# Gated linear attention with convolution, then a 32-expert top-4 mixture layer

A Trainium2 kernel in raw Bass, and a series of changes to it. Each change is traced through the code, then its result is given.

The kernel mixes 256 tokens with gated linear attention and a short convolution, adds the output projection to `xs`, normalises and routes each token to four of 32 experts, then runs the experts in items of 64 slots. SP streams weight chunks into an eleven-slot ring: `s_slot` counts arrivals by 16 per DMA, and `s_used` counts chunks that PE has consumed. PE makes all matrix products and transposes in eight PSUM banks, ScalarE and VectorE evacuate them, and Pool makes masks and index tables. The engines are ordered by hand-placed semaphores alone, and many SBUF tensors lie over others that are dead by then. Experts with more than one block of tokens get extra items in a dynamic loop whose end is read from `n_items`.

## The inputs

The reference program's inputs, by name, type and shape:

~~~text
x: float32 [1, 256, 1024]
norm_mix_g: float32 [1, 1024]
w_in: float32 [1, 1024, 3088]
conv_w: float32 [1, 3, 512]
w_gk_up: float32 [1, 16, 256]
b_gk_up: float32 [1, 256]
gla_norm_g: float32 [1, 128]
w_out: float32 [1, 1024, 1024]
norm_ffn_g: float32 [1, 1024]
w_router: float32 [1, 1024, 32]
b_router: float32 [1, 32]
w_gate_up: float32 [1, 32, 1024, 2048]
b_gate_up: float32 [1, 32, 2048]
w_down: float32 [1, 32, 1024, 1024]
b_down: float32 [1, 32, 1024]
norm_final_g: float32 [1024]
~~~

## The kernel

This version passes the check below. Parts that the changes do not touch are left out, as marked.

~~~python
import numpy as np
import concourse.bass as bass
from concourse import mybir
from contextlib import ExitStack
P = 128
D = 1024
T = 256
TT = T // P
KT = D // P
CONV = 512
CT = CONV // P
TAPS = 3
HEADS = 4
DK = 64
DV = 128
PAIRS = HEADS // 2
CH = 64
NCH = T // CH
RANK = 16
NORMALIZER = 16.0
E = 32
TOP = 4
F = 1024
LIMIT = 7.0
ALPHA = 1.702
EPS = 1e-5
SLOTS = 64
BLOCKS = T // SLOTS
EXTRA = T * TOP // SLOTS
TABLE = E + 2 * EXTRA
SPLITS = P // E
assert SPLITS == 4
COL_BGK, COL_GLA, COL_CONV, COL_FFN, COL_MIX = 0, 2, 3, 3 + TAPS * CT, 3 + TAPS * CT + KT
NCOLS = COL_MIX + KT
CHUNK = 4096
SLOT_BYTES = 4 * CHUNK
RING = 11
BIG = 3.0e38
MIX_CHUNKS = 8
MIX_SLOTS = 6
QK, VV, GG, UU, CC, BB, WO = range(7)
ITEM_CHUNKS = 6
HALF = 512
ORDER = (2, 3, 4, 5, 6, 7, 8, 9, 0, 1, 10)
LOADED_BEFORE = (2, 2, 1, 1, 1, 1, 0, 0, 0, 0, 0)
LAST = (E - 1) * ITEM_CHUNKS
SPARE = [ORDER[(LAST + ITEM_CHUNKS + j) % RING] for j in range(RING - ITEM_CHUNKS)]
LOW = 16928
KEPT = 32192
assert LOW + KEPT + RING * SLOT_BYTES <= 229344
def mix_slot(m):
    return m % MIX_SLOTS
def expert_slot(it, j):
    g = it * ITEM_CHUNKS + j if isinstance(it, int) else LAST + j
    return ORDER[g % RING]
def expert_loaded(it, j):
    g = it * ITEM_CHUNKS + j if isinstance(it, int) else LAST + j
    n = LOADED_BEFORE[ORDER[g % RING]] + g // RING + 1
    return 16 * n if isinstance(it, int) else (it + (n - (E - 1))) * 16
def build(nc, x, cols_in, w_in, w_gk_down, w_gk_up, w_out, w_router, b_router, w_gate_up, b_gate_up, w_down, b_down, norm_final_g, out):
    f32 = mybir.dt.float32
    f32r = mybir.dt.float32r
    i32 = mybir.dt.int32
    ALU = mybir.AluOpType
    ACT = mybir.ActivationFunctionType
    AX = mybir.AxisListType
    ds = bass.ds
    x_v = x[0].rearrange("(t p) d -> p t d", p=P)
    out_v = out[0].rearrange("(t p) d -> p t d", p=P)
    ctx = ExitStack()
    with ctx:
        def sem(name):
            return ctx.enter_context(nc.semaphore(name))
        def at(name, shape, offset, dt=f32):
            return nc.alloc_sbuf_tensor_at(name, shape, dt, offset=LOW + offset)
        def row(names, offset, limit):
            made = []
            for name, shape, dt in names:
                made.append(at(name, shape, offset, dt))
                offset += -(-4 * int(np.prod(shape[1:])) // 32) * 32
            assert offset <= limit, (names[0][0], offset, limit)
            return made
        def slot_at(i):
            return KEPT + i * SLOT_BYTES
        ring = [at(f"ring{i}", [P, CHUNK], slot_at(i)) for i in range(RING)]
        xs = at("x_sb", [P, TT, D], 0)
        y_t = at("y_t", [P, KT, T], 8192)
        gu_sb, x_t, p_row, p_gate = row((("gu_sb", [P, 2, HALF], f32), ("x_t", [P, KT, SLOTS], f32),
                                         ("p_row", [P, TT, SLOTS], f32), ("p_gate", [P, TT, P], f32)), 8192, 16384)
        x_row = at("x_row", [P, HALF], 8192)
        z = at("z", [P, HALF], 8192 + 2048)
        gates4 = at("gates4", [P, TT, SPLITS, E], 8192 + 2048)
        gates_t = at("gates_t", [P, TT, P], 8192 + 3072)
        act, gu_b = row((("act", [P, F // P, SLOTS], f32), ("gu_b", [P, 2, 4, SLOTS], f32)), 16384, 20480)
        bdn = at("bdn", [P, HALF], 16384)
        (p_t, g_lim, u_lim, g_sig, bias_t, ident, ones, before, slot1, gates, rank1, chosen, table, table_f,
         cols, ss, ss3, rest, root, var, lnv, rstd, tmp2, eps_c, one_c, n_items, cnt, more, block_c, boff_c, exp_c, place, extra1,
         hot, n_f) = row((
             ("p_t", [P, T], f32), ("g_lim", [P, 4, SLOTS], f32), ("u_lim", [P, 4, SLOTS], f32),
             ("g_sig", [P, 4, SLOTS], f32), ("bias_t", [P, 2, F // P, E], f32), ("ident", [P, P], f32),
             ("ones", [P, P], f32), ("before", [P, P], f32), ("slot1", [P, P], f32), ("gates", [P, TT, E], f32),
             ("rank1", [P, TT, E], f32), ("chosen", [P, TT, E], f32), ("table", [1, 2 * TABLE], i32),
             ("table_f", [1, 2 * TABLE], f32), ("cols", [P, NCOLS], f32), ("ss", [P, TT], f32),
             ("ss3", [P, 3], f32), ("rest", [P, 2], f32), ("root", [P, TT], f32), ("var", [P, TT], f32), ("lnv", [P, TT], f32), ("rstd", [P, TT], f32), ("tmp2", [P, TT], f32),
             ("eps_c", [P, 1], f32), ("one_c", [P, 1], f32), ("n_items", [1, 2], i32), ("cnt", [E, 1], f32),
             ("more", [E, BLOCKS - 1], f32), ("block_c", [E, BLOCKS - 1], f32), ("boff_c", [E, BLOCKS - 1], f32),
             ("exp_c", [E, 1], f32), ("place", [E, BLOCKS - 1], f32), ("extra1", [E, EXTRA], f32),
             ("hot", [E, BLOCKS - 1, EXTRA], f32), ("n_f", [1, BLOCKS - 1], f32)), 20480, KEPT)
        gk, la, lb, e_neg, e_rem, k_rem, reset, wgk, gkl = row((
            ("gk", [P, PAIRS, T], f32), ("la", [P, PAIRS, T], f32), ("lb", [P, PAIRS, T], f32),
            ("e_neg", [P, PAIRS, T], f32), ("e_rem", [P, PAIRS, T], f32), ("k_rem", [P, PAIRS, T], f32),
            ("reset", [P, PAIRS * NCH, CH], f32), ("wgk", [P, KT, RANK], f32), ("gkl", [RANK, T], f32)),
            slot_at(6), slot_at(7))
        qk, k_dec, q_dec, e_pos, k_row, wgu = row((
            ("qk", [P, 2, PAIRS, T], f32), ("k_dec", [P, PAIRS, 2, T], f32), ("q_dec", [P, PAIRS, T], f32),
            ("e_pos", [P, PAIRS, T], f32), ("k_row", [P, TT, PAIRS * P], f32), ("wgu", [RANK, PAIRS, P], f32)),
            slot_at(7), slot_at(8))
        o_r = qk[:, :, :, :].rearrange("p a b t -> p (a b) t")
        o_sq = k_dec[:, :, :, :].rearrange("p a b t -> p (a b) t")
        v_row, state, sc = row((
            ("v_row", [P, TT, HEADS * DV], f32), ("state", [P, NCH - 1, PAIRS, 2, DV], f32),
            ("sc", [P, TT, HEADS, P], f32)), slot_at(8), slot_at(9))
        g_t, sil, conv, u_t = row((
            ("g_t", [P, HEADS, T], f32), ("sil", [P, HEADS, T], f32), ("conv", [P, CT, T], f32),
            ("u_t", [P, CT, T], f32)), slot_at(9), slot_at(10))
        h_row = at("h_row", [P, TT, D], slot_at(9))
        h_t, u_pad, wr, wr_g, br_bc, lg, left, ex, lmax, four, ngt = row((
            ("h_t", [P, KT, T], f32), ("u_pad", [P, CT, T + TAPS - 1], f32), ("wr", [P, KT, E], f32),
            ("wr_g", [P, KT, E], f32), ("br_bc", [P, E], f32), ("lg", [P, TT, E], f32), ("left", [P, TT, E], f32),
            ("ex", [P, TT, E], f32), ("lmax", [P, TT, 8], f32), ("four", [P, TT, 8], f32),
            ("ngt", [P, TT], f32)), slot_at(10), slot_at(11))
        y_out = at("y_out", [P, TT, D], slot_at(SPARE[0]))
        g_bc = at("g_bc", [P, D], slot_at(SPARE[0]) + 8192)
        slot1x = at("slot1x", [P, BLOCKS, P], slot_at(SPARE[0]) + 12288)
        bank = [ctx.enter_context(nc.psum_tensor(f"bank{i}", [P, 512], f32)) for i in range(8)]
        y_ps = [[bank[4 + 2 * t + n] for n in range(2)] for t in range(TT)]
# ... lines 137 to 195 left out
        s_mixed = sem("router_space_free")
        s_p0 = sem("first_p_row_ready")
        s_p = sem("p_row_ready")
        s_xg = sem("x_gathered")
# ... lines 200 to 208 left out
        s_ul = sem("up_limited")
        s_um = sem("up_times_gate")
        s_sig = sem("sigmoid_ready")
        s_av = sem("activation_ready")
        s_dn = sem("down_ready")
        s_z = sem("z_ready")
        s_y = sem("item_added")
        s_x3 = sem("x3_ready")
        s_fin = sem("out_ready")
        s_slot1x = sem("slot_table_ready")
        s_out = sem("out_stored")
        s_dve = sem("dve_step")
        s_pool = sem("pool_step")
        PROJ = [(QK, 0), (QK, 1), ("gk", 0), (VV, 0), (VV, 1), (GG, 0), (GG, 1),
                (UU, 0), (UU, 1), (CC, 0), (CC, 1), (BB, 0), (BB, 1)]
        OUT_BANK = (5, 6, 1, 2, 7)
        TURN_BANK = ((0, 3), (0, 6))
        def two_tiles(n):
            return bank[n % 4][:, :].rearrange("p (a t) -> p a t", a=2)
        def chunk_view(c, k):
            return ring[mix_slot(c)][:, :].rearrange("p (k n) -> p k n", k=k)
        def weights(it, j):
            return ring[expert_slot(it, j)][:, :].rearrange("p (k a n) -> p k a n", k=4, a=2)
        block = ctx.enter_context(nc.Block())
        @block.sync
        def _(sp):
            for t in range(TT):
                sp.dma_start(xs[:, t, :], x_v[:, t, :]).then_inc(s_x[t], 16)
            for c in range(MIX_CHUNKS):
                if c >= MIX_SLOTS:
                    sp.wait_ge(s_used, c - MIX_SLOTS + 1)
                src = w_in[c] if c < WO else w_out[c - WO]
                sp.dma_start(ring[mix_slot(c)][:, :], src).then_inc(s_slot[mix_slot(c)], 16)
            def load(it, j, e):
                if isinstance(e, int):
                    src = w_gate_up[e, j] if j < 4 else w_down[e, j - 4]
                else:
                    src = (w_gate_up[ds(e, 1), j] if j < 4 else w_down[ds(e, 1), j - 4]).rearrange("e p n -> p (e n)")
                sp.dma_start(ring[expert_slot(it, j)][:, :], src).then_inc(s_slot[expert_slot(it, j)], 16)
            for it in range(E):
                for j in range(ITEM_CHUNKS):
                    g = it * ITEM_CHUNKS + j
                    if g < 4:
                        sp.wait_ge(s_used, 2 + g + 1)
# ... lines 253 to 269 left out
                    else:
                        sp.wait_ge(s_used, MIX_CHUNKS + g - RING + 1)
                    load(it, j, it)
                    if it == 8 and j == 0:
                        sp.wait_ge(s_items, 1)
                        n = sp.value_load(n_items[0:1, 0:1], min_val=E, max_val=E + EXTRA)
            sp.wait_ge(s_used, MIX_CHUNKS + LAST + ITEM_CHUNKS - RING + 1)
            sp.dma_start(g_bc[:, :], norm_final_g.rearrange("(a d) -> a d", a=1).partition_broadcast(P)[:, 0, :]).then_inc(s_gfin, 16)
            with sp.If(n > E):
                with sp.Fori(E, n) as it:
                    sp.wait_ge(s_table, 1)
                    e = sp.value_load(table[0:1, ds(it, 1)], min_val=0, max_val=E - 1)
                    for j in range(ITEM_CHUNKS):
                        sp.wait_ge(s_used, it * ITEM_CHUNKS + (MIX_CHUNKS + j + 1 - ITEM_CHUNKS))
                        load(it, j, e)
            for t in range(TT):
# ... lines 286 to 289 left out
        def _(pool):
            steps = [0]
            def link(ins):
                steps[0] += 1
                ins.then_inc(s_pool, 1)
                pool.wait_ge(s_pool, steps[0])
# ... lines 296 to 321 left out
            pool.iota(table_f[:, 0:E], pattern=[[1, E]], base=0,
                      channel_multiplier=0, allow_small_or_imprecise_dtypes=True).then_inc(s_const, 1)
            for t in range(TT):
                pool.wait_ge(s_sck, 2 * (t + 1))
                pool.affine_select(out=sc[:, t, :, :], in_=sc[:, t, :, :], compare_op=ALU.is_ge, fill=0.0,
                                   base=0, pattern=[[0, HEADS], [1, P]], channel_multiplier=-1).then_inc(s_mask, 1)
            pool.wait_ge(s_used, MIX_CHUNKS + LAST + ITEM_CHUNKS - RING + 1)
            pool.iota(slot1x[:, :, :], pattern=[[SLOTS, BLOCKS], [0, 2], [1, SLOTS]], base=1,
                      channel_multiplier=0, allow_small_or_imprecise_dtypes=True).then_inc(s_slot1x, 1)
        @block.scalar
        def _(act_e):
# ... lines 333 to 337 left out
            def square_sum(t, junk):
                act_e.activation(junk, xs[:, t, :], ACT.Square, accum_out=ss[:, t:t + 1]).then_inc(s_ss, 1)
            roots = [0]
            def rsqrt(t, total, plus):
                roots[0] += 1
                c = slice(t, t + 1)
                act_e.activation(lnv[:, c], total, ACT.Ln, scale=1.0 / D, bias=plus).then_inc(s_lv, 1)
                act_e.wait_ge(s_lv, roots[0])
                act_e.activation(root[:, c], lnv[:, c], ACT.Exp, scale=-0.5).then_inc(s_rs, 1)
# ... lines 347 to 359 left out
            act_e.dma_start(wr[:, :, :], w_router.rearrange("p (k n) -> p k n", k=KT)).then_inc(s_late, 16)
            act_e.dma_start(br_bc[:, :], b_router.partition_broadcast(P)[:, 0, :]).then_inc(s_late, 16)
            act_e.dma_start(bias_t[:, :, :, :], b_gate_up.rearrange("p (a f e) -> p a f e", a=2, f=F // P)).then_inc(s_bias, 16)
            for i in range(SPLITS):
# ... lines 364 to 409 left out
            def keep_x2(n, t, k0, k1, dst_bank):
                act_e.wait_ge(s_tr, 4 + n + 1)
                c0 = k0 % 4 * P
                act_e.copy(h_t[:, k0:k1, t * P:(t + 1) * P],
                           dst_bank[:, c0:c0 + (k1 - k0) * P].rearrange("p (a t) -> p a t", t=P)).then_inc(s_trA, 1)
            def square_part(i, c0, c1, junk):
                act_e.wait_ge(s_x2, 2 + i + 1)
                act_e.activation(junk, xs[:, 1, c0:c1], ACT.Square, accum_out=ss3[:, i:i + 1]).then_inc(s_ss, 1)
            act_e.wait_ge(s_x2, 2)
            square_sum(0, h_t[:, :, P:T])
            act_e.wait_ge(s_ss, TT + 1)
            rsqrt(0, ss[:, 0:1], eps_c[:, 0:1])
            keep_x2(0, 0, 0, 4, bank[0])
            keep_x2(1, 0, 4, 8, bank[3])
            square_part(0, 0, 512, h_t[:, 4:8, P:T])
            keep_x2(2, 1, 0, 4, bank[0])
            square_part(1, 512, 768, p_t[:, :])
            keep_x2(3, 1, 4, 6, bank[6])
            square_part(2, 768, 1024, p_t[:, :])
            act_e.wait_ge(s_rest, 1)
            act_e.wait_ge(s_ss, TT + 4)
            rsqrt(1, ss3[:, 2:3], rest[:, 0:1])
            act_e.wait_ge(s_lgk, 1)
            act_e.activation(ex[:, :, :], ex[:, :, :], ACT.Exp).then_inc(s_le, 1)
            act_e.preload_act_table_set("sigmoid_and_others")
            def keep_gathered(it):
                act_e.wait_ge(s_xg, it + 1)
                act_e.copy(x_row[:, :], bank[3][:, :]).then_inc(s_xr, 1)
            def evacuate(it, following):
                def keep_gate_up(h):
                    act_e.wait_ge(s_used, it * ITEM_CHUNKS + (MIX_CHUNKS + 2 * h + 2))
                    act_e.copy(gu_sb[:, h, :], bank[h][:, :]).then_inc(s_guk, 1)
                def sigmoid(h):
                    act_e.wait_ge(s_gl, it * 2 + (h + 1))
                    act_e.activation(g_sig[:, :, :], g_lim[:, :, :], ACT.Sigmoid, scale=ALPHA).then_inc(s_sig, 1)
                act_e.wait_ge(s_pt, it + 1)
                act_e.copy(p_t[:, :], bank[3][:, 0:T]).then_inc(s_ptk, 1)
                keep_gate_up(0)
                sigmoid(0)
# ... lines 449 to 457 left out
            for it in range(E):
                if it == 2:
                    act_e.wait_ge(s_items, 1)
                    n = act_e.value_load(n_items[0:1, 0:1], min_val=E, max_val=E + EXTRA)
                evacuate(it, it + 1 if it + 1 < E else None)
            with act_e.If(n > E):
# ... lines 464 to 473 left out
        def _(dve):
            steps = [0]
            def link(ins):
                steps[0] += 1
                ins.then_inc(s_dve, 1)
                dve.wait_ge(s_dve, steps[0])
            made = [0]
            def rstd_of(t, total, plus):
                c = slice(t, t + 1)
                dve.tensor_scalar(var[:, c], total, -0.5 / D, plus, ALU.mult, ALU.add).then_inc(s_rstd, 1)
                dve.wait_ge(s_rs, made[0] // 3 + 1)
                dve.wait_ge(s_rstd, made[0] + 1)
                dve.scalar_tensor_tensor(out=tmp2[:, c], in0=root[:, c], scalar=root[:, c], in1=var[:, c],
                                         op0=ALU.mult, op1=ALU.mult).then_inc(s_rstd, 1)
                dve.wait_ge(s_rstd, made[0] + 2)
                dve.scalar_tensor_tensor(out=rstd[:, c], in0=tmp2[:, c], scalar=1.5, in1=root[:, c],
                                         op0=ALU.add, op1=ALU.mult).then_inc(s_rstd, 1)
                dve.wait_ge(s_rstd, made[0] + 3)
                made[0] += 3
            for t in range(TT):
# ... lines 494 to 532 left out
            def keep_scores(t):
                dve.wait_ge(s_sc, t + 1)
                src = bank[5 + t][:, :].rearrange("p (h c) -> p h c", h=HEADS)
                for a in range(2):
                    r = slice(CH * a, CH * (a + 1))
                    dve.tensor_copy(sc[r, t, :, r], src[r, :, r]).then_inc(s_sck, 1)
# ... lines 539 to 582 left out
            for i in range(2):
                r = slice(2 * i, 2 * i + 2)
                dve.wait_ge(s_pj, 12 + i)
                dve.tensor_tensor(y_t[:, r, :], two_tiles(11 + i), conv[:, r, :], ALU.mult).then_inc(s_yconv, 1)
            dve.wait_ge(s_late, 16 * 2)
            dve.tensor_tensor(wr_g[:, :, :], wr[:, :, :],
                              cols[:, COL_FFN:COL_FFN + KT].rearrange("p (k a) -> p k a", a=1).broadcast_to([P, KT, E]),
                              ALU.mult).then_inc(s_wr, 1)
            def add_out(n, t, c0, c1, src):
                dve.wait_ge(s_op, n + 1)
                dve.tensor_tensor(xs[:, t, c0:c1], xs[:, t, c0:c1], src, ALU.add).then_inc(s_x2, 1)
            def choose(t):
                link(dve.scalar_tensor_tensor(out=lg[:, t, :], in0=bank[4][:, t * E:(t + 1) * E], scalar=rstd[:, t:t + 1],
                                              in1=br_bc[:, :], op0=ALU.mult, op1=ALU.add))
                link(dve.max(out=lmax[:, t, :], in_=lg[:, t, :]))
                link(dve.tensor_copy(four[:, t, 0:TOP], lmax[:, t, 0:TOP]))
                link(dve.match_replace(out=left[:, t, :], in_to_replace=four[:, t, :], in_values=lg[:, t, :], imm_value=-BIG))
                dve.tensor_tensor(chosen[:, t, :], left[:, t, :], lg[:, t, :], ALU.not_equal).then_inc(s_cho, 1)
            def rank_and_place(t):
                dve.wait_ge(s_rk, t + 1)
                link(dve.scalar_tensor_tensor(out=rank1[:, t, :], in0=bank[5][:, t * E:(t + 1) * E], scalar=1.0,
                                              in1=chosen[:, t, :], op0=ALU.add, op1=ALU.mult))
                dve.tensor_scalar(p_row[:, t, :], slot1[:, 0:SLOTS], rank1[:, t, 0:1], rstd[:, t:t + 1],
                                  ALU.is_equal, ALU.mult).then_inc(s_p0, 1)
            dve.memset(four[:, :, TOP:8], BIG)
            add_out(0, 0, 0, 512, bank[OUT_BANK[0]][:, :])
            add_out(1, 0, 512, 1024, bank[OUT_BANK[1]][:, :])
            dve.wait_ge(s_ss, TT + 1)
            rstd_of(0, ss[:, 0:1], -0.5 * EPS)
            add_out(2, 1, 0, 512, bank[OUT_BANK[2]][:, :])
            dve.wait_ge(s_lg, 1)
            choose(0)
            add_out(3, 1, 512, 768, bank[OUT_BANK[3]][:, 0:256])
            dve.wait_ge(s_const, 3)
            rank_and_place(0)
            dve.wait_ge(s_ss, TT + 3)
            link(dve.tensor_tensor(rest[:, 1:2], ss3[:, 0:1], ss3[:, 1:2], ALU.add))
            link(dve.tensor_scalar(rest[:, 0:1], rest[:, 1:2], 1.0 / D, EPS, ALU.mult, ALU.add))
            dve.tensor_scalar(rest[:, 1:2], rest[:, 0:1], -0.5, None, ALU.mult).then_inc(s_rest, 1)
            dve.wait_ge(s_rest, 1)
            add_out(4, 1, 768, 1024, bank[OUT_BANK[4]][:, 0:256])
            dve.wait_ge(s_tr, 4 + 5)
            dve.tensor_copy(h_t[:, 6:8, P:T], bank[6][:, 2 * P:4 * P].rearrange("p (a t) -> p a t", a=2)).then_inc(s_trD, 1)
            dve.wait_ge(s_ss, TT + 4)
            rstd_of(1, ss3[:, 2:3], rest[:, 1:2])
            dve.wait_ge(s_lg, 2)
            choose(1)
            rank_and_place(1)
            link(dve.tensor_tensor(ex[:, :, :], lg[:, :, :], lmax[:, :, 0:1].broadcast_to([P, TT, E]), ALU.subtract))
            dve.sem_inc(s_lgk, 1)
            dve.wait_ge(s_le, 1)
            link(dve.tensor_tensor(ex[:, :, :], ex[:, :, :], chosen[:, :, :], ALU.mult))
            link(dve.tensor_reduce(ngt[:, :], ex[:, :, :], AX.X, ALU.add))
            link(dve.reciprocal(ngt[:, :], ngt[:, :]))
            dve.tensor_tensor(gates[:, :, :], ex[:, :, :],
                              ngt[:, :].rearrange("p (t a) -> p t a", a=1).broadcast_to([P, TT, E]), ALU.mult).then_inc(s_gtk, 1)
            dve.wait_ge(s_gtk, 1)
            def place_rows(e, slots):
                for t in range(TT):
                    dve.tensor_scalar(p_row[:, t, :], slots, rank1[:, t, ds(e, 1)], rstd[:, t:t + 1],
                                      ALU.is_equal, ALU.mult)
            def place_gates(e, slots2):
                for t in range(TT):
                    ins = dve.tensor_scalar(p_gate[:, t, :], slots2, rank1[:, t, ds(e, 1)],
                                            gates[:, t, ds(e, 1)], ALU.is_equal, ALU.mult)
                ins.then_inc(s_p, 1)
            def keep_turned(it):
                dve.wait_ge(s_xT, it + 1)
                g = cols[:, COL_FFN:COL_FFN + KT].rearrange("p (a f s) -> p a f s", a=2, s=1)
                dve.tensor_tensor(x_t[:, :, :].rearrange("p (a f) s -> p a f s", a=2),
                                  bank[3][:, :].rearrange("p (f a s) -> p a f s", f=4, a=2),
                                  g.broadcast_to([P, 2, 4, SLOTS]), ALU.mult).then_inc(s_xt, 1)
            keep_turned(0)
            place_gates(0, slot1[:, :])
            dve.tensor_copy(gates4[:, :, :, :], gates[:, :, :].rearrange("p t (a e) -> p t a e", a=1)
                            .broadcast_to([P, TT, SPLITS, E])).then_inc(s_gtk, 1)
            dve.wait_ge(s_cnt, 1)
            link(dve.tensor_copy(cnt[:, :], bank[7][0:E, 256:257]))
            dve.tensor_scalar(more[:, :], block_c[:, :], cnt[:, 0:1], None, ALU.is_lt).then_inc(s_more, 1)
            dve.wait_ge(s_pref, 1)
            link(dve.tensor_reduce(n_f[0:1, 0:1], bank[7][0:1, 64:64 + BLOCKS - 1], AX.X, ALU.add))
            dve.tensor_scalar(n_items[0:1, 0:1], n_f[0:1, 0:1], float(E), None, ALU.add).then_inc(s_items, 1)
            link(dve.tensor_copy(place[:, :], bank[7][0:E, 0:BLOCKS - 1]))
            tot = BLOCKS - 1
            for b in range(1, BLOCKS - 1):
                for a in range(b):
                    link(dve.tensor_tensor(place[:, b:b + 1], place[:, b:b + 1], bank[7][0:E, tot + a:tot + a + 1], ALU.add))
            link(dve.scalar_tensor_tensor(out=place[:, :], in0=place[:, :], scalar=1.0, in1=more[:, :],
                                          op0=ALU.add, op1=ALU.mult))
            for b in range(BLOCKS - 1):
                ins = dve.tensor_scalar(hot[:, b, :], extra1[:, :], place[:, b:b + 1], None, ALU.is_equal)
            ins.then_inc(s_hot, 1)
            dve.wait_ge(s_gt, 1)
            dve.tensor_copy(gates_t[:, :, :], bank[6][:, 0:T].rearrange("e (t p) -> e t p", t=TT)).then_inc(s_gtk, 1)
            dve.wait_ge(s_tab, 1)
            for a in range(2):
                link(dve.tensor_copy(table_f[0:1, a * TABLE + E:a * TABLE + E + EXTRA], bank[7][0:1, 128 + a * EXTRA:128 + (a + 1) * EXTRA]))
            dve.tensor_copy(table[0:1, :], table_f[0:1, :]).then_inc(s_table, 1)
            dve.wait_ge(s_bias, 16 * (1 + SPLITS))
            dve.wait_ge(s_mixed, 1)
            def activate(it, e, following):
                def biased(h):
                    dve.wait_ge(s_gu, it * 2 + (h + 1))
                    dve.tensor_tensor(gu_b[:, :, :, :],
                                      bank[2][:, :].rearrange("p (f a s) -> p a f s", a=2, f=4),
                                      bias_t[:, :, 4 * h:4 * h + 4, ds(e, 1)]
                                      .broadcast_to([P, 2, 4, SLOTS]), ALU.add).then_inc(s_gur, 1)
                def limited(h):
                    dve.wait_ge(s_gur, it * 2 + (h + 1))
                    dve.tensor_scalar(g_lim[:, :, :], gu_b[:, 0, :, :], LIMIT, None, ALU.min).then_inc(s_gl, 1)
                    dve.tensor_scalar(u_lim[:, :, :], gu_b[:, 1, :, :], LIMIT, -LIMIT, ALU.min, ALU.max).then_inc(s_ul, 1)
                def multiplied(h):
                    dve.wait_ge(s_ul, it * 2 + (h + 1))
                    dve.wait_ge(s_gl, it * 2 + (h + 1))
                    dve.scalar_tensor_tensor(out=u_lim[:, :, :], in0=u_lim[:, :, :], scalar=1.0,
                                             in1=g_lim[:, :, :], op0=ALU.add, op1=ALU.mult).then_inc(s_um, 1)
                def activated(h):
                    dve.wait_ge(s_sig, it * 2 + (h + 1))
                    dve.wait_ge(s_um, it * 2 + (h + 1))
                    dve.tensor_tensor(act[:, 4 * h:4 * h + 4, :], g_sig[:, :, :], u_lim[:, :, :], ALU.mult).then_inc(s_av, 1)
# ... lines 703 to 742 left out
        def _(pe):
# ... lines 744 to 816 left out
            for i in range(2):
                dst = bank[(7, 4)[i]]
                for h in range(2 * i, 2 * i + 2):
                    for t in range(TT):
                        c0 = (h % 2) * T + t * P
                        mm(dst[:, c0:c0 + P], v_row[:, t, h * DV:(h + 1) * DV], sc[:, t, h, :], start=True, stop=False)
                        for n in range(2 * t, 2 * t + 2):
                            if n == 0:
                                continue
                            c1 = c0 + CH * (n % 2)
                            ins = mm(dst[:, c1:c1 + CH], state[:, n - 1, h // 2, h % 2, :],
                                     q_dec[:, h // 2, n * CH:(n + 1) * CH], start=False, stop=n % 2 == 1)
                ins.then_inc(s_o, 1)
            project(9)
            project(10)
            for i in range(2):
                pe.wait_ge(s_osq, i + 1)
                pe.wait_ge(s_sck, 2 * (i + 1))
                mm(bank[5 + i][:, :], ones[:, :], o_sq[:, 2 * i:2 * i + 2, :].rearrange("p a t -> p (a t)"),
                   start=True, stop=True).then_inc(s_ms, 1)
            project(11)
            project(12)
            pe.wait_ge(s_ygla, 2)
            def out_project(t, n, c0, c1, js, last):
                w = chunk_view(WO + n, KT)
                if t == 0:
                    pe.wait_ge(s_slot[mix_slot(WO + n)], 32)
                ks = list(range(CT, KT)) + list(range(CT))
                for j in js:
                    k = ks[j]
                    if t == 0 and n == 0 and k in (0, 2):
                        pe.wait_ge(s_yconv, k // 2 + 1)
                    ins = mm(bank[OUT_BANK[2 * t + n + (c0 > 0)]][:, 0:c1 - c0], y_t[:, k, t * P:(t + 1) * P], w[:, k, c0:c1],
                             start=j == 0, stop=j == KT - 1)
                if last:
                    ins.then_inc(s_op, 1)
            def transpose_x(t, k0, k1, ready):
                pe.wait_ge(s_x2, ready)
                for k in range(k0, k1):
                    ins = nc.tensor.transpose(bank[TURN_BANK[t][k // 4]][:, k % 4 * P:(k % 4 + 1) * P],
                                              xs[:, t, k * P:(k + 1) * P], ident[:, :])
                ins.then_inc(s_tr, 1)
            def logits(t, k0, k1):
                for k in range(k0, k1):
                    ins = mm(bank[4][:, t * E:(t + 1) * E], h_t[:, k, t * P:(t + 1) * P], wr_g[:, k, :],
                             start=k == 0, stop=k == KT - 1)
                if k1 == KT:
                    ins.then_inc(s_lg, 1)
            def gather(ts=range(TT)):
                for t in ts:
                    for a in range(2):
                        ins = mm(bank[3][a * SLOTS:(a + 1) * SLOTS, :], p_row[:, t, :], xs[:, t, a * HALF:(a + 1) * HALF],
                                 start=t == 0, stop=t == TT - 1)
                if TT - 1 in ts:
                    ins.then_inc(s_xg, 1)
            every = range(KT)
            out_project(0, 0, 0, 512, every, True)
            out_project(0, 1, 0, 512, every, True)
            out_project(1, 0, 0, 512, range(0, 4), False)
            pe.wait_ge(s_trA, 2)
            transpose_x(0, 0, 4, 1)
            transpose_x(0, 4, 8, 2)
            out_project(1, 0, 0, 512, range(4, KT), True)
            pe.wait_ge(s_wr, 1)
            pe.wait_ge(s_trA, 4)
            logits(0, 0, KT)
            out_project(1, 1, 0, 256, every, True)
            transpose_x(1, 0, 4, 3)
            pe.wait_ge(s_cho, 1)
            pe.wait_ge(s_const, 3)
            mm(bank[5][:, 0:E], before[:, :], chosen[:, 0, :], start=True, stop=True).then_inc(s_rk, 1)
            pe.wait_ge(s_trA, 5)
            logits(1, 0, 4)
            out_project(1, 1, 256, 512, range(0, 4), False)
            transpose_x(1, 4, 6, 4)
            out_project(1, 1, 256, 512, range(4, KT), True)
            pe.wait_ge(s_trA, 6)
            logits(1, 4, 6)
            pe.wait_ge(s_op, 5)
            pe.sem_inc(s_used, 2)
            transpose_x(1, 6, 8, 5)
            pe.wait_ge(s_trD, 3)
            logits(1, 6, 8)
            pe.wait_ge(s_p0, 1)
            mm(bank[5][:, E:2 * E], ones[:, :], chosen[:, 0, :], start=True, stop=False)
            gather([0])
            pe.wait_ge(s_cho, 2)
            mm(bank[5][:, E:2 * E], before[:, :], chosen[:, 1, :], start=False, stop=True).then_inc(s_rk, 1)
            for t in range(TT):
                ins = mm(bank[7][0:E, 256:257], chosen[:, t, :], ones[:, 0:1], start=t == 0, stop=t == TT - 1)
            ins.then_inc(s_cnt, 1)
            pe.wait_ge(s_p0, 2)
            gather([1])
            nb = BLOCKS - 1
            def turn_gathered(it):
                pe.wait_ge(s_xr, it + 1)
                for f in range(4):
                    ins = nc.tensor.transpose(bank[3][:, f * P:(f + 1) * P], x_row[:, f * P:(f + 1) * P], ident[:, :])
                ins.then_inc(s_xT, 1)
            turn_gathered(0)
            def count_extras():
                pe.wait_ge(s_gtk, 2)
                for t in range(TT):
                    ins = nc.tensor.transpose(bank[6][:, t * P:(t + 1) * P],
                                              gates4[:, t, :, :].rearrange("p a e -> p (a e)"), ident[:, :])
                ins.then_inc(s_gt, 1)
                pe.wait_ge(s_more, 1)
                mm(bank[7][0:E, 0:nb], before[0:E, 0:E], more[:, :], start=True, stop=True)
                mm(bank[7][0:E, nb:2 * nb], ones[0:E, 0:E], more[:, :], start=True, stop=True)
                mm(bank[7][0:1, 64:64 + nb], ones[0:E, 0:1], more[:, :], start=True, stop=True).then_inc(s_pref, 1)
            def fill_table():
                pe.wait_ge(s_hot, 1)
                for a in range(2):
                    for b in range(nb):
                        ins = mm(bank[7][0:1, 128 + a * EXTRA:128 + (a + 1) * EXTRA],
                                 exp_c[:, 0:1] if a == 0 else boff_c[:, b:b + 1], hot[:, b, :],
                                 start=b == 0, stop=b == nb - 1)
                ins.then_inc(s_tab, 1)
            def start_sums():
                pe.wait_ge(s_gtk, 3)
                pe.wait_ge(s_bias, 16 * (1 + SPLITS))
                pe.wait_ge(s_table, 1)
                for t in range(TT):
                    for nn in range(2):
                        i = 2 * t + nn
                        ins = mm(y_ps[t][nn][:, :], gates_t[i * E:(i + 1) * E, t, :], bdn[i * E:(i + 1) * E, :],
                                 start=True, stop=True, tile_position=(i * E, 0))
                ins.then_inc(s_mixed, 1)
            def products(it, following):
                def gate_up(j, ks):
                    h = j // 2
                    w = weights(it, j)
                    if 0 in ks:
                        pe.wait_ge(s_slot[expert_slot(it, j)], expert_loaded(it, j))
                    for kk in ks:
                        k = 4 * (j % 2) + kk
                        for a in range(2):
                            ins = mm(bank[h][a * SLOTS:(a + 1) * SLOTS, :], x_t[:, k, :], w[:, kk, a, :],
                                     start=k == 0, stop=k == KT - 1)
                    if 3 in ks:
                        ins.then_inc(s_used, 1)
# ... lines 958 to 972 left out
                def turn(h):
                    pe.wait_ge(s_guk, it * 2 + (h + 1))
                    if h == 1:
                        pe.wait_ge(s_gur, it * 2 + 1)
                    for f in range(4):
                        ins = nc.tensor.transpose(bank[2][:, f * P:(f + 1) * P], gu_sb[:, h, f * P:(f + 1) * P], ident[:, :])
                    ins.then_inc(s_gu, 1)
# ... lines 980 to 1009 left out
                for t in range(TT):
                    for nn in range(2):
                        r = slice(nn * SLOTS, (nn + 1) * SLOTS)
                        mm(y_ps[t][nn][:, :], p_t[r, t * P:(t + 1) * P], z[r, :],
                           start=False, stop=False, skip_group_check=True).then_inc(s_y, 1)
            for it in range(E):
                if it == 2:
# ... lines 1017 to 1026 left out
_INS = ["x", "cols", "w_in", "w_gk_down", "w_gk_up", "w_out", "w_router", "b_router", "w_gate_up", "b_gate_up",
# ... lines 1028 to 1044 left out
def kernel(**inputs):
# ... lines 1046 to 1052 left out
    for name in _INS:
        a = _np.ascontiguousarray(inputs[name])
        arrays[f"in_{name}"] = a
        args.append(nc.dram_tensor(f"in_{name}", a.shape, _mybir.dt.from_np(a.dtype), kind="ExternalInput").ap())
    args.append(nc.dram_tensor("out", (1, T, D), _mybir.dt.float32, kind="ExternalOutput").ap())
# ... lines 1058 to 1061 left out
~~~

## The check

Each version is built for the chip and then run in the instruction-level simulator with its race detector on. The run must end, and the outputs must be finite and agree with the reference within bounds. A version can fail by a data race (a PSUM bank conflict among them), a semaphore race, a deadlock, NaN or inf, wrong values, a read of memory that it has not written, or a refusal by the build. The simulator fills memory that was never written with NaN and refuses most reads of bytes that still belong to an earlier tile.

## Change 1, to the kernel above

~~~diff
--- before.py
+++ after.py
@@ -884,22 +884,23 @@
             transpose_x(1, 0, 4, 3)
             pe.wait_ge(s_cho, 1)
             pe.wait_ge(s_const, 3)
-            mm(bank[5][:, 0:E], before[:, :], chosen[:, 0, :], start=True, stop=True).then_inc(s_rk, 1)
+            mm(bank[5][:, 0:E], before[:, :], chosen[:, 0, :], start=True, stop=True)
+            mm(bank[5][:, E:2 * E], ones[:, :], chosen[:, 0, :], start=True, stop=False).then_inc(s_rk, 1)
             pe.wait_ge(s_trA, 5)
             logits(1, 0, 4)
-            out_project(1, 1, 256, 512, range(0, 4), False)
+            out_project(1, 1, 256, 512, range(0, 3), False)
             transpose_x(1, 4, 6, 4)
-            out_project(1, 1, 256, 512, range(4, KT), True)
+            out_project(1, 1, 256, 512, range(3, 6), False)
+            pe.wait_ge(s_p0, 1)
+            gather([0])
             pe.wait_ge(s_trA, 6)
             logits(1, 4, 6)
+            out_project(1, 1, 256, 512, range(6, KT), True)
             pe.wait_ge(s_op, 5)
             pe.sem_inc(s_used, 2)
             transpose_x(1, 6, 8, 5)
             pe.wait_ge(s_trD, 3)
             logits(1, 6, 8)
-            pe.wait_ge(s_p0, 1)
-            mm(bank[5][:, E:2 * E], ones[:, :], chosen[:, 0, :], start=True, stop=False)
-            gather([0])
             pe.wait_ge(s_cho, 2)
             mm(bank[5][:, E:2 * E], before[:, :], chosen[:, 1, :], start=False, stop=True).then_inc(s_rk, 1)
             for t in range(TT):
~~~

The change issues the `ones` matmul into `bank[5][:, E:2 * E]` before the first `s_rk` increment, moves `gather([0])` earlier, and splits the last `out_project` into three parts around it. Two things are to be checked: whether `bank[3]` and `p_row[:, 0, :]` are free and ready when `gather([0])` runs, and whether the sums left open in `bank[5]`, `bank[3]` and `bank[7]` survive the matmuls now between their parts.

`transpose_x(0, 4, 8, 2)` fills `bank[3]`, and ACT's `keep_x2(1, 0, 4, 8, bank[3])` empties it. PE has passed `pe.wait_ge(s_trA, 4)` before `logits(0, 0, KT)`, so the bank is free. `p_row[:, 0, :]` is written by the instruction that increments `s_p0`, and PE waits for it. DVE gets there on `s_op` 4 and `s_rk` 1, both given by matmuls issued earlier. `p_row` starts 6144 bytes into `y_t`, over `y_t[:, 6, 0:128]`; the unfinished `out_project` parts read columns 128 to 255.

The `ones` matmul has `start=True`, which by the Trainium skill's PSUM page clears a bank's written bits and leaves its data, so `bank[5][:, 0:E]` stays readable, and DVE reads it on the `s_rk` 1 that this matmul now gives. The next `bank[5]` matmul has `start=False` and stands behind `s_cho` 2, which DVE gives after `rank_and_place(0)`.

Between the two `gather` halves PE writes banks 4, 7, 6 and 5. Between the `bank[7]` parts it writes banks 6, 3 and 4. No open sum has its bits cleared.

Verdict: it passes the check.

Result: the version passed the check.

## Change 2, on top of change 1

~~~diff
--- before.py
+++ after.py
@@ -221,7 +221,7 @@
         s_pool = sem("pool_step")
         PROJ = [(QK, 0), (QK, 1), ("gk", 0), (VV, 0), (VV, 1), (GG, 0), (GG, 1),
                 (UU, 0), (UU, 1), (CC, 0), (CC, 1), (BB, 0), (BB, 1)]
-        OUT_BANK = (5, 6, 1, 2, 7)
+        OUT_BANK = (5, 6, 1, 2)
         TURN_BANK = ((0, 3), (0, 6))
         def two_tiles(n):
             return bank[n % 4][:, :].rearrange("p (a t) -> p a t", a=2)
@@ -423,9 +423,9 @@
             keep_x2(1, 0, 4, 8, bank[3])
             square_part(0, 0, 512, h_t[:, 4:8, P:T])
             keep_x2(2, 1, 0, 4, bank[0])
-            square_part(1, 512, 768, p_t[:, :])
+            square_part(1, 512, 768, bank[7][:, 0:256])
             keep_x2(3, 1, 4, 6, bank[6])
-            square_part(2, 768, 1024, p_t[:, :])
+            square_part(2, 768, 1024, bank[7][:, 256:512])
             act_e.wait_ge(s_rest, 1)
             act_e.wait_ge(s_ss, TT + 4)
             rsqrt(1, ss3[:, 2:3], rest[:, 0:1])
@@ -620,7 +620,7 @@
             link(dve.tensor_scalar(rest[:, 0:1], rest[:, 1:2], 1.0 / D, EPS, ALU.mult, ALU.add))
             dve.tensor_scalar(rest[:, 1:2], rest[:, 0:1], -0.5, None, ALU.mult).then_inc(s_rest, 1)
             dve.wait_ge(s_rest, 1)
-            add_out(4, 1, 768, 1024, bank[OUT_BANK[4]][:, 0:256])
+            add_out(4, 1, 768, 1024, bank[OUT_BANK[3]][:, 256:512])
             dve.wait_ge(s_tr, 4 + 5)
             dve.tensor_copy(h_t[:, 6:8, P:T], bank[6][:, 2 * P:4 * P].rearrange("p (a t) -> p a t", a=2)).then_inc(s_trD, 1)
             dve.wait_ge(s_ss, TT + 4)
@@ -657,7 +657,7 @@
             dve.tensor_copy(gates4[:, :, :, :], gates[:, :, :].rearrange("p t (a e) -> p t a e", a=1)
                             .broadcast_to([P, TT, SPLITS, E])).then_inc(s_gtk, 1)
             dve.wait_ge(s_cnt, 1)
-            link(dve.tensor_copy(cnt[:, :], bank[7][0:E, 256:257]))
+            link(dve.tensor_copy(cnt[:, :], bank[5][0:E, 2 * E:2 * E + 1]))
             dve.tensor_scalar(more[:, :], block_c[:, :], cnt[:, 0:1], None, ALU.is_lt).then_inc(s_more, 1)
             dve.wait_ge(s_pref, 1)
             link(dve.tensor_reduce(n_f[0:1, 0:1], bank[7][0:1, 64:64 + BLOCKS - 1], AX.X, ALU.add))
@@ -846,7 +846,7 @@
                     k = ks[j]
                     if t == 0 and n == 0 and k in (0, 2):
                         pe.wait_ge(s_yconv, k // 2 + 1)
-                    ins = mm(bank[OUT_BANK[2 * t + n + (c0 > 0)]][:, 0:c1 - c0], y_t[:, k, t * P:(t + 1) * P], w[:, k, c0:c1],
+                    ins = mm(bank[OUT_BANK[2 * t + n]][:, c0:c1], y_t[:, k, t * P:(t + 1) * P], w[:, k, c0:c1],
                              start=j == 0, stop=j == KT - 1)
                 if last:
                     ins.then_inc(s_op, 1)
@@ -884,8 +884,8 @@
             transpose_x(1, 0, 4, 3)
             pe.wait_ge(s_cho, 1)
             pe.wait_ge(s_const, 3)
-            mm(bank[5][:, 0:E], before[:, :], chosen[:, 0, :], start=True, stop=True)
-            mm(bank[5][:, E:2 * E], ones[:, :], chosen[:, 0, :], start=True, stop=False).then_inc(s_rk, 1)
+            mm(bank[5][:, 0:E], before[:, :], chosen[:, 0, :], start=True, stop=True).then_inc(s_rk, 1)
+            mm(bank[5][:, E:2 * E], ones[:, :], chosen[:, 0, :], start=True, stop=False)
             pe.wait_ge(s_trA, 5)
             logits(1, 0, 4)
             out_project(1, 1, 256, 512, range(0, 3), False)
@@ -904,7 +904,7 @@
             pe.wait_ge(s_cho, 2)
             mm(bank[5][:, E:2 * E], before[:, :], chosen[:, 1, :], start=False, stop=True).then_inc(s_rk, 1)
             for t in range(TT):
-                ins = mm(bank[7][0:E, 256:257], chosen[:, t, :], ones[:, 0:1], start=t == 0, stop=t == TT - 1)
+                ins = mm(bank[5][0:E, 2 * E:2 * E + 1], chosen[:, t, :], ones[:, 0:1], start=t == 0, stop=t == TT - 1)
             ins.then_inc(s_cnt, 1)
             pe.wait_ge(s_p0, 2)
             gather([1])
~~~

The change puts both halves of the last output projection in `bank[2]`, sends two `square_part` outputs to `bank[7]`, moves the count to `bank[5]`, and increments `s_rk` one matmul earlier. Two things are to be checked: whether PE's writes to `bank[2][:, 256:512]` are kept apart from `add_out`'s read of `bank[2][:, 0:256]`, and whether PE's `bank[5]` matmuls are kept apart from `rank_and_place`'s reads.

`out_project(1, 1, 0, 256, every, True)` fills `bank[2][:, 0:256]` and brings `s_op` to 4, on which `add_out(3, ...)` reads it and brings `s_x2` to 4. PE's next `bank[2]` write, the part with `range(0, 3)`, follows the waits for `s_x2` 3, `s_cho` 1, `s_const` 3 and `s_trA` 5, none of which covers that read. DVE gives `s_cho` 1 before `add_out(3, ...)`, and `s_x2` 4 is first awaited by PE in the later `transpose_x(1, 4, 6, 4)`. This pair is unordered.

In `bank[5]`, `.then_inc(s_rk, 1)` now sits on the `before` matmul, and the `ones` matmul into columns 32 to 63 is PE's next instruction. `rank_and_place(0)` waits for `s_rk` 1 and reads `bank[5][:, 0:E]`, so nothing holds that read back until the `ones` matmul has ended. The Trainium skill's PSUM page says that a PE write and a VectorE read of one bank and quadrant collide whatever their columns.

The `bank[5]` pair is met first: the `bank[2]` write stands behind the `s_trA` wait and four `logits` matmuls. The counting matmuls after `s_rk` 2 likewise run beside `rank_and_place(1)`.

Verdict: it fails with a data race.

Result: the version failed with a data race.

~~~text
PsumBankConflict: PSUM bank conflict (core 0): DVE READ(bank5) and the earlier PE WRITE(bank5) both use PSUM bank 5, partitions 0-31, and nothing orders them: the earlier instruction is PE instruction #296 and engine DVE is only synchronized with PE instructions through #295. Two engines may not access one 2048-byte PSUM bank within the same 32-partition quadrant at the same time, reads included and whether or not their bytes overlap (here partitions 0-127 on PE and 0-127 on DVE): the bank is one single-ported RAM per partition and the hardware does not arbitrate. On trn2 the NEFF runs to completion and NRT reports TRAINIUM_NC_ERROR_TYPE_PSUM_COLLISION (NRT_EXEC_COMPLETED_WITH_ERR, code 1004), a colliding read can return corrupted data and a colliding Activation or DVE write is mostly dropped; measured for every pairing of a PE write, an Activation read or write and a DVE read or write in one block, clean across quadrants and across banks. Order the two with a semaphore wait, or put them on different banks. (neuron-cc's scheduler fences such pairs, in a pass concourse does not run; Tile serializes the accesses to each PSUM bank.)
[cut]
~~~

## Change 3, to the kernel above

~~~diff
--- before.py
+++ after.py
@@ -42,7 +42,7 @@
 ITEM_CHUNKS = 6
 HALF = 512
 ORDER = (2, 3, 4, 5, 6, 7, 8, 9, 0, 1, 10)
-LOADED_BEFORE = (2, 2, 1, 1, 1, 1, 0, 0, 0, 0, 0)
+IN_HALVES = (9, 11)
 LAST = (E - 1) * ITEM_CHUNKS
 SPARE = [ORDER[(LAST + ITEM_CHUNKS + j) % RING] for j in range(RING - ITEM_CHUNKS)]
 LOW = 16928
@@ -53,10 +53,18 @@
 def expert_slot(it, j):
     g = it * ITEM_CHUNKS + j if isinstance(it, int) else LAST + j
     return ORDER[g % RING]
+def loads_by_chunk():
+    slots = [2, 2, 1, 1, 1, 1, 0, 0, 0, 0, 0]
+    made = []
+    for g in range(E * ITEM_CHUNKS):
+        slots[ORDER[g % RING]] += 2 if g in IN_HALVES else 1
+        made.append(slots[ORDER[g % RING]])
+    return made
+LOADS = loads_by_chunk()
 def expert_loaded(it, j):
-    g = it * ITEM_CHUNKS + j if isinstance(it, int) else LAST + j
-    n = LOADED_BEFORE[ORDER[g % RING]] + g // RING + 1
-    return 16 * n if isinstance(it, int) else (it + (n - (E - 1))) * 16
+    if isinstance(it, int):
+        return 16 * LOADS[it * ITEM_CHUNKS + j]
+    return (it + (LOADS[LAST + j] - (E - 1))) * 16
 def build(nc, x, cols_in, w_in, w_gk_down, w_gk_up, w_out, w_router, b_router, w_gate_up, b_gate_up, w_down, b_down, norm_final_g, out):
     f32 = mybir.dt.float32
     f32r = mybir.dt.float32r
~~~

The change replaces `LOADED_BEFORE` with a table `LOADS`, built by `loads_by_chunk`, which counts two loads for the chunks in `IN_HALVES` and one for every other chunk. Two things are to be checked: whether the `s_slot` increments made by `load` for chunks 9 and 11 match the counts that `expert_loaded` returns, and whether later waits on the same slots, including those of the extra items, match the loads issued before them.

`load` issues one `dma_start` per chunk with `then_inc(s_slot[expert_slot(it, j)], 16)`, for every chunk. Chunk 9 is item 1, `j` 3, and `ORDER[9]` is slot 1. That slot took mix chunks 1 and 7, so chunk 9 brings its semaphore to 16 * 3 = 48. `LOADS[9]` is 2 + 2 = 4, and `expert_loaded(1, 3)` returns 64. Chunk 11, in slot 2, is asked for 64 too, where three loads give 48.

The next load into slot 1 is chunk 20. SP issues it behind `sp.wait_ge(s_used, MIX_CHUNKS + g - RING + 1)`, which is 8 + 20 - 11 + 1 = 18. `s_used` counts 8 mix chunks, six of item 0 and three of item 1, hence 17 when PE reaches chunk 9 in `gate_up`. The eighteenth increment is the one on chunk 9's own last matmul.

PE therefore waits for a fourth load that SP holds until PE has consumed chunk 9. The later waits on slots 1 and 2, the extra items' slot 2 included, are one load too high as well, but PE never gets to them. ACT and DVE starve behind PE.

Verdict: it deadlocks.

Result: the version deadlocked.

~~~text
DeadlockException: Deadlock detected!
simulate(): machine quiescent with 45 timeline(s) still parked — deadlock:
  core 0 I-1579: parked on SemWait { wait: SyncWait { sync_type: semaphore, id: 180, ant_name: Some("gate_up_transposed"), wait_mode: sem_ge_imm, wait_value: Some(4), wait_reg: None }, receive_overhead_ns: 7 }
  core 0 I-1581: parked on DeviceAcquire { device: Engine { engine: DVE, component: WAIT_STAGE }, role: OTHER, parts: DeviceParts { mask: 65535, mode: 0 } }
  core 0 I-1582: parked on DeviceAcquire { device: Engine { engine: DVE, component: WAIT_STAGE }, role: OTHER, parts: DeviceParts { mask: 65535, mode: 0 } }
  core 0 I-1584: parked on DeviceAcquire { device: Engine { engine: DVE, component: WAIT_STAGE }, role: OTHER, parts: DeviceParts { mask: 65535, mode: 0 } }
[cut]
~~~
